# A change to a kernel

A Trainium2 kernel in Tile. Each change is traced through the code before it is run; then its result is given, and at the end why.

## The inputs

From the reference program:

~~~python
D_MODEL = 2048
BATCH = 1
SEQ = 256
DEPTH = 2
N_META = 16
D_MIX = 2 * D_MODEL
EPS = 1e-6
POOL_WIDTH = D_MIX // 4
POOL_WINDOWS = (2, 4, 8, 16)
POOL_GROUP = POOL_WIDTH // 4
SSD_WIDTH = D_MIX // 2
SSD_HEADDIM = 64
SSD_HEADS = SSD_WIDTH // SSD_HEADDIM
SSD_GROUPS = 4
SSD_STATE = 128
SSD_CONV = 4
SSD_CHUNK = 128
SSD_CONV_DIM = SSD_WIDTH + 2 * SSD_GROUPS * SSD_STATE
ATTN_WIDTH = D_MIX // 4
ATTN_HEADDIM = 128
ATTN_HEADS = ATTN_WIDTH // ATTN_HEADDIM
ATTN_KV_HEADS = 2
IDX_HEADS = 16
IDX_HEADDIM = 64
INDEX_TOPK = 256
Q_BLOCK = 128
ROPE_THETA = 500000.0
ROPE_FRACTION = 4
SPLIT_SIZES = (POOL_WIDTH, POOL_WIDTH,
               SSD_WIDTH, SSD_CONV_DIM, SSD_HEADS,
               ATTN_HEADS * ATTN_HEADDIM,
               ATTN_KV_HEADS * ATTN_HEADDIM,
               ATTN_KV_HEADS * ATTN_HEADDIM,
               ATTN_WIDTH,
               IDX_HEADS * IDX_HEADDIM, IDX_HEADDIM, IDX_HEADS)
D_IN = sum(SPLIT_SIZES)
_drawn_inputs = setup_inputs
def setup_inputs(seed: int = 0) -> dict:
    key = jax.random.key(seed)
    ks = jax.random.split(key, 14)
    f = jnp.float32
    x = jax.random.normal(ks[0], (BATCH, SEQ, D_MODEL), f)
    meta_tokens = jax.random.normal(ks[1], (N_META, D_MODEL), f)
    pre_norm_w = 1.0 + 0.1 * jax.random.normal(ks[2], (DEPTH, D_MODEL), f)
    post_norm_w = 1.0 + 0.1 * jax.random.normal(ks[3], (DEPTH, D_MODEL), f)
    w_in = jax.random.normal(ks[4], (DEPTH, D_MODEL, D_IN), f) * D_MODEL ** -0.5
    pool_w = jax.random.normal(ks[5], (DEPTH, len(POOL_WINDOWS), POOL_GROUP, POOL_GROUP), f) * POOL_GROUP ** -0.5
    pool_scale = 1.0 + 0.1 * jax.random.normal(ks[6], (DEPTH, POOL_WIDTH), f)
    conv_w = jax.random.normal(ks[7], (DEPTH, SSD_CONV, SSD_CONV_DIM), f) * SSD_CONV ** -0.5
    conv_b = 0.01 * jax.random.normal(ks[8], (DEPTH, SSD_CONV_DIM), f)
    dt0 = jnp.exp(jax.random.uniform(ks[9], (DEPTH, SSD_HEADS), f)
                  * (math.log(0.1) - math.log(0.001)) + math.log(0.001))
    dt_bias = dt0 + jnp.log(-jnp.expm1(-dt0))
    a_log = jnp.log(jax.random.uniform(ks[10], (DEPTH, SSD_HEADS), f, minval=1.0, maxval=16.0))
    d_skip = 1.0 + 0.1 * jax.random.normal(ks[11], (DEPTH, SSD_HEADS), f)
    ssd_norm_w = 1.0 + 0.1 * jax.random.normal(ks[12], (DEPTH, SSD_WIDTH), f)
    w_out = jax.random.normal(ks[13], (DEPTH, D_MIX, D_MODEL), f) * D_MIX ** -0.5
    return {'x': x, 'meta_tokens': meta_tokens, 'pre_norm_w': pre_norm_w, 'post_norm_w': post_norm_w,
            'w_in': w_in, 'pool_w': pool_w, 'pool_scale': pool_scale, 'conv_w': conv_w, 'conv_b': conv_b,
            'dt_bias': dt_bias, 'a_log': a_log, 'd_skip': d_skip, 'ssd_norm_w': ssd_norm_w, 'w_out': w_out}
def setup_inputs(seed=0):
    import zlib
    import numpy as np
    out = dict(_drawn_inputs(seed))
    spreads = {}
    factors = {'conv_b': 4.119}
    for name, (base, spread) in spreads.items():
        noise = np.random.default_rng([zlib.crc32(name.encode()), seed]).standard_normal(out[name].shape)
        drawn = base * np.exp(spread * noise) if base else spread * noise
        out[name] = __import__('jax').numpy.asarray(drawn.astype(out[name].dtype))
    for name, factor in factors.items():
        out[name] = (out[name] * factor).astype(out[name].dtype)
    return out
~~~

## The kernel

This version passes the check below. Parts that the changes do not touch are left out, as marked.

~~~python
import math
from contextlib import ExitStack
import numpy as np
import concourse.bass as bass
import concourse.tile as tile
from concourse import mybir
from concourse._compat import with_exitstack
F32 = mybir.dt.float32
F32R = mybir.dt.float32r
AF = mybir.ActivationFunctionType
OP = mybir.AluOpType
AX = mybir.AxisListType
PSUM = bass.MemoryType.PSUM
DRAM = bass.MemoryType.DRAM
P = 128
T = 272
NM = 16
DM = 2048
EPS = 1e-6
NEG = -1.0e30
SEG = ((16, 144, 0, 144), (144, 272, 144, 416))
NCONV = 24
PRE, POST, CW, CB, NW, PSC, DSK = 0, 16, 32, 128, 152, 168, 176
NPAR = 192
class Plan:
    def __init__(self):
# ... lines 27 to 30 left out
        b = []
        def add(kind, i, s0, s1=None):
            s1 = s0 + P if s1 is None else s1
            b.append((kind, i, (s0, s1)))
        for i in range(4):
# ... lines 36 to 52 left out
        for _, _, ss in b:
            for s in ss:
                cols.append(np.arange(s, s + P))
        self.cols = np.concatenate(cols)
PLAN = Plan()
QSIDE = ("iq", "q", "ag", "z", "pg")
RAWB, HIB = 5, 6
UPDG = (3, 5, 7)
SQV = (3, 6)
PVW = (2, 2, 2, 3)
IQW = 3
NWV = (0,1)
I32 = mybir.dt.int32
RSQ = float(0x5F3759DF)
@with_exitstack
def hybrid(ctx: ExitStack, tc: tile.TileContext, I, out, dbg=None, layers=2):
    nc = tc.nc
    dbg = dbg or {}
    const = ctx.enter_context(tc.tile_pool(name="const", bufs=1))
    slots = ctx.enter_context(tc.tile_pool(name="slots", bufs=1))
    wraw = ctx.enter_context(tc.tile_pool(name="wraw", bufs=RAWB))
    wsp = ctx.enter_context(tc.tile_pool(name="wsp", bufs=HIB))
    pr = ctx.enter_context(tc.tile_pool(name="pr", bufs=9))
    wk = ctx.enter_context(tc.tile_pool(name="wk", bufs=1))
    sm = ctx.enter_context(tc.tile_pool(name="sm", bufs=2))
    psg = ctx.enter_context(tc.tile_pool(name="psg", bufs=2, space=PSUM))
    psa = ctx.enter_context(tc.tile_pool(name="psa", bufs=4, space=PSUM))
    dram = ctx.enter_context(tc.tile_pool(name="dram", bufs=1, space=DRAM))
    ctx.enter_context(tc.manual_schedule())
    V, A, G, TE = nc.vector, nc.scalar, nc.gpsimd, nc.tensor
    def pair(name):
        return pr.tile([P, 2, T], F32, name=name, tag="pair")
    def aux(name):
        return psa.tile([P, 512], F32, name=name, tag="a")
    def dump(name, ap):
        if name in dbg:
            nc.gpsimd.dma_start(dbg[name], ap)
    def bc(ap, shape):
        return ap.to_broadcast(shape)
    gens = []
    def spawn(g, delay=0):
        gens.append([delay, g])
    def tick():
        for e in list(gens):
            if e[0] > 0:
                e[0] -= 1
                continue
            try:
                e[0] = (next(e[1]) or 1) - 1
            except StopIteration:
                gens.remove(e)
    blocks = PLAN.blocks
    nblk = len(blocks)
    NLEAD = 2
# ... lines 107 to 114 left out
    while j < len(seq):
        n = 1 + NLEAD if seq[j][0] == "m" else 1
        hseq += [(j + i, h) for h in range(2) for i in range(n)]
        j += n
# ... lines 119 to 121 left out
    def load(upto):
        while lpos[0] < min(upto, len(seq)):
            kind, l, b, q = seq[lpos[0]]
            n = P if kind == "m" else 256
            src = {"m": I["wm"], "i": I["wi"], "o": I["wo"]}[kind]
            src = src[l, q] if kind == "m" else src[l, b, q]
            r = wraw.tile([P, 4, n], F32, name=f"wr{lpos[0]}", tag="wr")
            nc.sync.dma_start(r, src)
            raws[lpos[0]] = r
            lpos[0] += 1
    def split(j):
        while hpos[0] < min(j, len(hseq)):
# ... lines 134 to 137 left out
            hi = wsp.tile([P, 2, r.shape[2]], F32R, name=f"wh{i}", tag="wh", bufs=HIB)
            A.copy(hi, r[:, 2 * h:2 * h + 2])
            his[i] = hi
            hpos[0] += 1
        while opos[0] < min(j - 1, len(hseq)):
# ... lines 143 to 145 left out
            lo = wsp.tile([P, 2, r.shape[2]], F32R, name=f"wl{i}", tag="wl", bufs=HIB - 1)
            V.tensor_tensor(lo, r[:, 2 * h:2 * h + 2], his[i].bitcast(F32), op=OP.subtract)
            los[i] = lo
            if h:
                raws.pop(w)
            opos[0] += 1
    def gemm_h(outs, u, half, c0, first, last):
        split(cur[0] + HIB)
        hi, lo = his.pop(cur[0]), los.pop(cur[0])
        cur[0] += 1
        for c, o in enumerate(outs):
            o = o[:, c0:T]
            for k2 in range(2):
                k = 2 * half + k2
                w_h, w_l = hi[:, k2, c * P:(c + 1) * P], lo[:, k2, c * P:(c + 1) * P]
                TE.matmul(o, w_h, u[:, 0, k, c0:T], start=first and k == 0, stop=False)
                TE.matmul(o, w_h, u[:, 1, k, c0:T], start=False, stop=False)
                TE.matmul(o, w_l, u[:, 0, k, c0:T], start=False, stop=last and k == 3)
    def gemm_q(outs, u, c0, first, last):
        for half in range(2):
            gemm_h(outs, u, half, c0, first, last)
    def gemm_t(outs, m, first, last):
        for half in range(2):
            split(cur[0] + HIB)
            hi, lo = his.pop(cur[0]), los.pop(cur[0])
            cur[0] += 1
            for b, o in enumerate(outs):
                for k2 in range(2):
                    k = 2 * half + k2
                    m_h, m_l = (m[:, i, k, NM + b * P:NM + (b + 1) * P] for i in range(2))
                    TE.matmul(o, m_h, hi[:, k2], start=first and k == 0, stop=False)
                    TE.matmul(o, m_l, hi[:, k2], start=False, stop=False)
                    TE.matmul(o, m_h, lo[:, k2], start=False, stop=last and k == 3)
    def newton(E, y, v, t):
        E.tensor_scalar(y.bitcast(I32), v.bitcast(I32), -0.5, RSQ, op0=OP.mult, op1=OP.add)
        for _ in range(3):
            E.tensor_tensor(t, y, y, op=OP.mult)
            if E is V:
                E.scalar_tensor_tensor(t, t, -0.5, v, op0=OP.mult, op1=OP.mult)
                E.scalar_tensor_tensor(y, t, 1.5, y, op0=OP.add, op1=OP.mult)
            else:
                E.tensor_tensor(t, t, v, op=OP.mult)
                E.tensor_scalar(t, t, -0.5, 1.5, op0=OP.mult, op1=OP.add)
                E.tensor_tensor(y, y, t, op=OP.mult)
    warm = const.tile([P, 1], F32, name="warm")
    V.memset(warm, 0.0)
    A.activation(warm, warm, AF.Copy)
    par = const.tile([P, 2, NPAR], F32, name="par")
    hs = [slots.tile([P, 8, T], F32, name=f"x{i}", tag=f"S{4 + i}") for i in range(2)]
    def load_x(eng, i, k):
        eng.dma_start(hs[i // 2][:, 4 * (i % 2) + k:4 * (i % 2) + k + 2], I["xT"][i, :, k:k + 2])
    load_x(nc.sync, 0, 0)
    nc.sync.dma_start(par, I["par"])
# ... lines 199 to 201 left out
    for i in range(1, 4):
        load_x(nc.sync, i, 0)
        load_x(nc.sync, i, 2)
        load(min(RAWB, 3 + i))
    xpad = []
    for i in range(2):
        t = const.tile([P, 2, 16 + T], F32, name=f"xpad{i}")
        G.memset(t[:, :, 0:16], 0.0)
        xpad.append(t)
    ikz = const.tile([P, 2, T], F32, name="ikz")
    G.memset(ikz, 0.0)
    cst = const.tile([P, 3, P], F32, name="cst")
    ident, ones, tri = cst[:, 0], cst[:, 1], cst[:, 2]
    dtc = const.tile([P, 2, 2, 32], F32, name="dtc")
    pfix = const.tile([P, 4, 16], F32, name="pfix")
    xpi = [0]
    def next_xpad():
        xpi[0] ^= 1
        return xpad[xpi[0]]
    h1d = dram.tile([4, P, 4, T], F32, name="h1d", tag="h1d")
    SHQ = [i ^ 16 for i in range(32)]
    SHI = [(i ^ 8) if i < 16 else i for i in range(32)]
    NB = (16, P, P)
    TB = ((0, 16), (16, 144), (144, 272))
    def layer(L, hs):
        t0 = 0 if L == 0 else NM
        last = L == layers - 1
        TQ = T - t0
        pa = par[:, L]
        if L == 0:
            SU, SA, SS, SP_ = (0, 1, 2, 3), (4, 5), (6, 7, 8, 9), (10, 11)
        else:
            SU, SA, SS, SP_ = (4, 5, 6, 7), (8, 9), (0, 1, 2, 3), (10, 11)
        SO, SR = (SU[0], SU[1]), (SU[2], SU[3])
        done = set()
        def until(key):
            while key not in done:
                yield 1
        us = [slots.tile([P, 2, 4, T], F32R, name=f"u{L}_{i}", tag=f"S{SU[i]}") for i in range(4)]
        acc = wk.tile([P, 2, T], F32, name="acc", tag="H")
        def hsl(i):
            return hs[i // 2][:, 4 * (i % 2):4 * (i % 2) + 4]
        def make_u(i, k0, k1):
            h, u = hsl(i), us[i]
            for k in range(k0, k1):
                pw = pa[:, PRE + 4 * i + k:PRE + 4 * i + k + 1]
                A.activation(u[:, 0, k], h[:, k], AF.Copy, scale=pw)
                V.scalar_tensor_tensor(u[:, 1, k], h[:, k], pw, u[:, 0, k].bitcast(F32),
                                       op0=OP.mult, op1=OP.subtract)
        def feed(p):
            make_u(p // 2, 2 * (p % 2), 2 * (p % 2) + 2)
        def square_u(p):
            s = acc if p == 0 else pair(f"sq{L}_{p}")
            A.activation(s, hs[p // 4][:, 2 * (p % 4):2 * (p % 4) + 2], AF.Square)
            if p:
                (V if p in SQV else G).tensor_tensor(acc, acc, s, op=OP.add)
        def g_r():
            for i in range(4):
# ... lines 260 to 263 left out
                if L:
                    nc.sync.dma_start(h1d[i], hsl(i))
                yield 1
            G.tensor_tensor(acc[:, 0], acc[:, 0], acc[:, 1], op=OP.add)
            yield 1
            ps = aux("psr")
            TE.matmul(ps[:, :T], ones, acc[:, 0], start=True, stop=True)
            v = acc[:, 0]
            V.tensor_scalar(v, ps[:, :T], 1.0 / DM, EPS, op0=OP.mult, op1=OP.add)
            newton(NWE[L], r, v, acc[:, 1])
            dump(f"r{L}", r)
            for i in (2, 3):
                G.tensor_tensor(rope[:, i], rope[:, i], r, op=OP.mult)
            done.add("r")
            yield 4
            for i in (0, 1):
                G.tensor_tensor(rope[:, i], rope[:, i], r, op=OP.mult)
        r = wk.tile([P, T], F32, name=f"r{L}", tag="r")
        rope = wk.tile([P, 4, T], F32, name=f"rope{L}", tag="rope")
        scm = wk.tile([P, 1088], F32, name="scm", tag="yg")
        sc, mb = scm[:, 0:416], scm[:, 432:864]
        kvt = wk.tile([P, 1536], F32, name="kvt", tag="xdt")
        kT = kvt[:, 0:544].rearrange("p (c t) -> p c t", c=2)
        vS = kvt[:, 544:544 + 768].rearrange("p (b d) -> p b d", b=3)
        def early():
            nc.gpsimd.dma_start(rope, I["rope"])
            if L == 0:
                nc.gpsimd.dma_start(dtc, I["dtc"])
                nc.gpsimd.dma_start(pfix, I["pfix"])
            nc.gpsimd.dma_start(mb, I["mask"])
            G.memset(vS[:, 0], 0.0)
        def rope_v(dst, ps, nch, c0, idx):
            b = 2 if idx else 0
            n = T - c0
            t = pair("ropet")
            for i, p_ in enumerate(ps if isinstance(ps, list) else [ps[:, :nch]]):
                p_ = p_[:, None, :] if isinstance(ps, list) else p_
                m = p_.shape[1]
                V.stream_shuffle(t[:, i:i + m, c0:T], p_[:, :, c0:T], SHI if idx else SHQ)
                V.tensor_tensor(dst[:, i:i + m, c0:T], p_[:, :, c0:T], bc(rope[:, b:b + 1, c0:T], [P, m, n]), op=OP.mult)
            G.tensor_tensor(t[:, :nch, c0:T], t[:, :nch, c0:T], bc(rope[:, b + 1:b + 2, c0:T], [P, nch, n]), op=OP.mult)
            G.tensor_tensor(dst[:, :nch, c0:T], dst[:, :nch, c0:T], t[:, :nch, c0:T], op=OP.add)
        def dump_m(name, ap):
            if name in dbg:
                nc.gpsimd.dma_start(dbg[name][:, :, t0:], ap[:, :, t0:])
        def evac_r(dst, ps, nch, c0):
            V.tensor_tensor(dst, ps[:, :nch, c0:T], bc(r[:, None, c0:T], [P, nch, T - c0]), op=OP.mult)
        iw = wk.tile([P, 2, 16], F32, name="iw", tag="iw")
        dt = wk.tile([P, 3, 32], F32, name="dt", tag="dt")
        cs = wk.tile([P, 3, 32], F32, name="cs", tag="cs")
        wd = wk.tile([P, 2, 32], F32, name="wd", tag="wd")
        dec = wk.tile([P, 32], F32, name="dec", tag="dec")
        csd = dram.tile([32, T], F32, name=f"csd{L}", tag=f"csd{L}")
        def post_misc(ps):
            yield from until("r")
            ps3 = ps[:, None, :]
            mt = pair("mt")
            V.tensor_tensor(mt[0:64, 0], ps[0:64, :T], r[0:64], op=OP.mult)
            ikp = pair("ikp")
            rope_v(ikp, ps3, 1, 0, True)
            G.tensor_copy(ikz[64:128, 1], ikp[64:128, 0])
            yield 1
            ptr = aux("ptr")
            pv_ = ptr[:, 0:144].rearrange("p (b c) -> p b c", b=3)
            for b, (s0, s1) in enumerate(TB):
                TE.transpose(pv_[0:s1 - s0, b], mt[0:48, 0, s0:s1], ident[0:48, 0:48])
            dx = sm.tile([P, 3, 48], F32, name="dx", tag="dx", bufs=1)
            G.memset(dx, 0.0)
            G.dma_start(ikz[0:64, 0], ikp[64:128, 0])
            yield 1
            done.add("ik")
            V.tensor_copy(dx[0:16, 0], pv_[0:16, 0])
            V.tensor_copy(dx[:, 1:3], pv_[:, 1:3])
            V.tensor_scalar(iw, dx[:, 1:3, 32:48], 2.0 ** -5, None, op0=OP.mult)
            done.add("iw")
            def st(name):
                return sm.tile([P, 3, 32], F32, name=name, tag=name, bufs=1)
            x_, n_, w_, z_, z2, p_ = (st(s) for s in ("sx", "sn", "sw", "sz", "sz2", "sp"))
            ae = sm.tile([P, 1, 32], F32, name="ae", tag="ae", bufs=1)
            V.tensor_tensor(x_, dx[:, :, 0:32], bc(dtc[:, L, 0:1], [P, 3, 32]), op=OP.add)
            V.scalar_tensor_tensor(n_, x_, -1.0, x_, op0=OP.mult, op1=OP.min)
            A.activation(w_, n_, AF.Exp)
            A.activation(ae[:, 0], dtc[:, L, 1], AF.Exp)
            yield 1
            V.tensor_scalar(n_, w_, 2.0, None, op0=OP.add)
            V.reciprocal(z_, n_)
            V.tensor_tensor(z_, z_, w_, op=OP.mult)
            V.tensor_tensor(z2, z_, z_, op=OP.mult)
            V.tensor_scalar(p_, z2, 1.0 / 17, None, op0=OP.mult)
            for c in (15, 13, 11):
                V.scalar_tensor_tensor(p_, p_, 1.0 / c, z2, op0=OP.add, op1=OP.mult)
            yield 1
            for c in (9, 7, 5, 3):
                V.scalar_tensor_tensor(p_, p_, 1.0 / c, z2, op0=OP.add, op1=OP.mult)
            V.scalar_tensor_tensor(p_, p_, 1.0, z_, op0=OP.add, op1=OP.mult)
            V.tensor_scalar(n_, x_, 0.0, None, op0=OP.max)
            V.scalar_tensor_tensor(dt, p_, 2.0, n_, op0=OP.mult, op1=OP.add)
            da = st("sda")
            V.scalar_tensor_tensor(da, dt, -1.0, bc(ae, [P, 3, 32]), op0=OP.mult, op1=OP.mult)
            yield 1
            pcs = aux("pcs")
            for b in range(3):
                n = NB[b]
                TE.matmul(pcs[0:n, 32 * b:32 * b + 32], tri[0:n, 0:n], da[0:n, b], start=True, stop=True)
            for b in range(2):
                n = NB[b]
                TE.matmul(pcs[:, 96 + 32 * b:128 + 32 * b], ones[0:n, :], da[0:n, b], start=True, stop=True)
            pct = aux("pct")
            for b, (s0, s1) in enumerate(TB):
                n = s1 - s0
                TE.matmul(pct[0:32, s0:s1], da[0:n, b], tri[0:n, 0:n], start=True, stop=True)
            yield 1
            V.tensor_copy(cs[0:16, 0], pcs[0:16, 0:32])
            V.tensor_copy(cs[:, 1:3], pcs[:, 32:96].rearrange("p (b h) -> p b h", b=2))
            V.tensor_tensor(wd[0:16, 0], pcs[0:16, 96:128], cs[0:16, 0], op=OP.subtract)
            V.tensor_tensor(wd[:, 1], pcs[:, 128:160], cs[:, 1], op=OP.subtract)
            A.activation(wd[0:16, 0], wd[0:16, 0], AF.Exp)
            A.activation(wd[:, 1], wd[:, 1], AF.Exp)
            A.activation(dec, pcs[:, 128:160], AF.Exp)
            cst_ = pr.tile([32, T], F32, name="csT", tag="pair")
# ... lines 384 to 389 left out
        mixA = [slots.tile([P, 2, 4, T], F32R, name=f"mixA{L}_{i}", tag=f"S{s}") for i, s in enumerate(SA)]
        mixS, mixP = [None] * 4, []
        def mix_out(mix, f, c0, n):
            m, c = mix
            A.copy(m[:, 0, c:c + n, c0:T], f)
            V.tensor_tensor(m[:, 1, c:c + n, c0:T], f, m[:, 0, c:c + n, c0:T].bitcast(F32), op=OP.subtract)
        def post_iq(i, ps):
            yield from until("r")
            qr = pair("iqr")
            rope_v(qr, ps, 2, t0, True)
            done.add(("ev", "iq", i))
            yield IQW if i == 0 else 2
            yield from until(("ev", "iq", 2))
            yield from until("ik")
            yield from until("iw")
            if i:
                yield from until(f"iq{i - 1}")
            pend = None
            for c in range(3):
                if c < 2:
                    pq = aux("pq1")
                    TE.matmul(pq[:, 0:288].rearrange("p (c s) -> p c s", c=2), qr[:, c, 16:144], ikz[:, :, 0:144],
                              start=True, stop=True)
                    s1 = pair("s1")[:, :, 0:144]
                    A.activation(s1, pq[:, 0:288].rearrange("p (c s) -> p c s", c=2), AF.Relu)
                    s2 = pair("s2")
                    for j in range(2):
                        pq2 = aux("pq2")
                        TE.matmul(pq2[:, 0:T], qr[:, c, 144:272], ikz[:, j], start=True, stop=True)
                        A.activation(s2[:, j], pq2[:, 0:T], AF.Relu)
                if pend is not None:
                    h0, p1, p2 = pend
                    for j in range(2):
                        for b, s in ((0, p1), (1, p2)):
                            _, _, m0, m1 = SEG[b]
                            w = iw[:, b, h0 + j:h0 + j + 1]
                            if h0 + j == 0:
                                V.tensor_scalar(sc[:, m0:m1], s[:, j], w, None, op0=OP.mult)
                            else:
                                V.scalar_tensor_tensor(sc[:, m0:m1], s[:, j], w, sc[:, m0:m1],
                                                       op0=OP.mult, op1=OP.add)
# ... lines 431 to 435 left out
            if i == 3:
                dump(f"sc{L}", sc)
                V.tensor_tensor(sc, sc, mb[:, 0:416], op=OP.add)
                for it in range(8):
                    for _, _, m0, m1 in SEG:
                        m8 = sm.tile([P, 8], F32, name="m8", tag="m8", bufs=4)
# ... lines 442 to 448 left out
        def post_k(i, ps):
            rope_v(kT, ps, 2, 0, False)
            done.add(("ev", "k", i))
            yield 2
            done.add("k")
        def post_v(i, ps):
            vt = pair("vt")
            evac_r(vt, ps, 2, 0)
            done.add(("ev", "v", i))
# ... lines 458 to 460 left out
            for c in range(2):
                TE.transpose(pv2[0:16, c * P:c * P + P], vt[:, c, 0:16], ident)
                for b in range(2):
                    TE.transpose(pv[:, b * 256 + c * P:b * 256 + c * P + P], vt[:, c, 16 + P * b:16 + P * b + P], ident)
            A.copy(vS[0:16, 0], pv2[0:16, 0:256])
            A.copy(vS[:, 1:3], pv.rearrange("p (b d) -> p b d", b=2))
            done.add("v")
        att = {}
        pti = [0]
        pTs = []
        def head(i, c, qr, ot):
            kv = (2 * i + c) // 4
            lg = pr.tile([P, 432], F32, name="lg", tag="pair")
            pl = aux("pl")
            TE.matmul(pl[:, 0:144], qr[:, c, 16:144], kT[:, kv, 0:144], start=True, stop=True)
            TE.matmul(pl[:, 144:416], qr[:, c, 144:272], kT[:, kv], start=True, stop=True)
            segs = [(0, 144, P), (144, 416, P)]
            if t0 == 0:
                TE.matmul(pl[0:16, 416:432], qr[:, c, 0:16], kT[:, kv, 0:16], start=True, stop=True)
                segs.append((416, 432, 16))
            SC = 128.0 ** -0.5
# ... lines 482 to 485 left out
            nm = [sm.tile([P, 1], F32, name="nm", tag=f"nm{j}") for j in range(len(segs))]
            su = [sm.tile([P, 1], F32, name="su", tag=f"su{j}") for j in range(len(segs))]
            for j, (a0, a1, n) in enumerate(segs):
                V.tensor_reduce(nm[j][0:n], lg[0:n, a0:a1], op=OP.max, axis=AX.X, negate=True)
            yield 1
            for j, (a0, a1, n) in enumerate(segs):
                A.activation(lg[0:n, a0:a1], lg[0:n, a0:a1], AF.Exp, bias=nm[j][0:n], accum_out=su[j][0:n])
            yield 1
            for j, (a0, a1, n) in enumerate(segs):
                V.reciprocal(nm[j][0:n], su[j][0:n])
                G.tensor_scalar(lg[0:n, a0:a1], lg[0:n, a0:a1], nm[j][0:n], None, op0=OP.mult)
            yield 2
            pt1 = aux("pt1")
# ... lines 499 to 506 left out
            if not pTs:
                for tag in ("xdd", "H"):
                    t = wk.tile([P, 656], F32, name="pT", tag=tag)
# ... lines 510 to 512 left out
            pT = pTs[pti[0]]
            A.copy(pT[0:16, t0:T], pt1[0:16, t0:T])
            A.copy(pT[:, T:656], pt2[:, 0:384])
            yield 1
            o = aux("po")
            vh = vS[:, :, kv * P:(kv + 1) * P]
            TE.matmul(o[:, t0:144], vh[:, 0], pT[:, t0:144], start=True, stop=False)
            TE.matmul(o[:, 16:144], vh[:, 1], pT[:, 272:400], start=False, stop=True)
            TE.matmul(o[:, 144:272], vh[:, 0], pT[:, 144:272], start=True, stop=False)
# ... lines 522 to 526 left out
        def post_q(i, ps):
            qr = pair("qr")
            rope_v(qr, ps, 2, t0, False)
            done.add(("ev", "q", i))
            ot = pair("ot")
            att[i] = ot
            yield 2
            for s in ("k", "v", "mb"):
                yield from until(s)
            h0, h1 = head(i, 0, qr, ot), head(i, 1, qr, ot)
            spawn(h0)
            spawn(h1, 2)
        def gate(ps, c0, key):
            g_ = pair("gate")
            evac_r(g_[:, :, c0:T], ps, 2, c0)
            done.add(("ev",) + key)
            yield 1
            A.activation(g_[:, :, c0:T], g_[:, :, c0:T], AF.Silu)
            yield 1
            return g_
        def post_ag(i, ps):
            g_ = yield from gate(ps, t0, ("ag", i))
            yield 1
            for c in range(2):
                yield from until(f"o{i}_{c}")
            ot = att.pop(i)
            G.tensor_tensor(g_[:, :, t0:T], g_[:, :, t0:T], ot[:, :, t0:T], op=OP.mult)
            yield 1
            dump_m(f"mixA{L}_{i}", g_)
            mix_out((mixA[i // 2], 2 * (i % 2)), g_[:, :, t0:T], t0, 2)
            done.add(f"mixA{i}")
# ... lines 558 to 571 left out
        def post_xs(i, ps):
# ... lines 573 to 577 left out
            if j == 0:
# ... lines 579 to 585 left out
                s["xdt"] = wk.tile([P, 3, 8, 64], F32, name="xdt", tag="xdt")
                s["xdd"] = wk.tile([P, 2, 8, 64], F32, name="xdd", tag="xdd")
                G.memset(s["xdd"][:, 0], 0.0)
                s["csb"] = slots.tile([P, 8, T], F32, name="csb", tag=f"S{SP_[0]}")
                nc.gpsimd.dma_start(s["csb"], csd[8 * g:8 * g + 8].rearrange("h t -> (h t)").partition_broadcast(P)
                                    .rearrange("p (h t) -> p h t", h=8))
                s["yg"] = wk.tile([P, 4, T], F32, name="yg", tag="yg")
# ... lines 593 to 620 left out
        def post_BC(g, ps):
            s = sd[g]
            x = pair("BC")
            bt = wk.tile([P, 2, P], F32, name="bt", tag="bt")
# ... lines 625 to 639 left out
            if t0 == 0:
                TE.matmul(pc[0:16, 256:272], bT[:, 0:16], cT[:, 0:16], start=True, stop=True)
            A.copy(bt[0:16, 0], pb[0:16, 0:P])
            A.copy(bt[:, 1], pb[:, P:2 * P])
            cbm = wk.tile([P, T], F32, name="cbm", tag="cbm")
            V.tensor_tensor(cbm[:, 16:].rearrange("p (b l) -> p b l", b=2),
                            pc[:, 0:256].rearrange("p (b l) -> p b l", b=2), bc(tri[:, None], [P, 2, P]), op=OP.mult)
            if t0 == 0:
                V.tensor_tensor(cbm[0:16, 0:16], pc[0:16, 256:272], tri[0:16, 0:16], op=OP.mult)
            for j in range(2):
                yield from until(f"xdd{g}_{j}")
            yield 1
            H = wk.tile([P, 2, 8, 64], F32, name="H", tag="H")
            s["H"] = H
            xdd = s["xdd"]
            p0 = aux("pst0")
            TE.matmul(p0, bt[:, 0], xdd[:, 0].rearrange("p h d -> p (h d)"), start=True, stop=True)
            p1 = aux("pst1")
            TE.matmul(p1, bt[:, 1], xdd[:, 1].rearrange("p h d -> p (h d)"), start=True, stop=True)
            A.copy(H[:, 0].rearrange("p h d -> p (h d)"), p0)
            G.tensor_tensor(H[:, 1], H[:, 0], bc(dec[:, 8 * g:8 * g + 8].unsqueeze(2), [P, 8, 64]), op=OP.mult)
            csb = s["csb"]
            M = slots.tile([P, 8, T], F32, name="M", tag=f"S{SP_[1]}")
            s["M"] = M
            for c in range(4):
                spawn(decay(g, c, M, csb, cbm, cT), c)
            yield 1
            V.tensor_tensor(H[:, 1].rearrange("p h d -> p (h d)"), H[:, 1].rearrange("p h d -> p (h d)"), p1, op=OP.add)
        def decay(g, c, M, csb, cbm, cT):
            hh = slice(2 * c, 2 * c + 2)
            for h in range(2 * c, 2 * c + 2):
                hg = 8 * g + h
                for b in range(2):
                    sl = slice(16 + b * P, 144 + b * P)
                    V.tensor_scalar(M[:, h, sl], csb[:, h, sl], cs[:, 1 + b, hg:hg + 1], 0.0,
                                    op0=OP.subtract, op1=OP.min)
                if t0 == 0:
                    V.tensor_scalar(M[0:16, h, 0:16], csb[0:16, h, 0:16], cs[0:16, 0, hg:hg + 1], 0.0,
                                    op0=OP.subtract, op1=OP.min)
            yield 1
            A.activation(M[:, hh, 16:], M[:, hh, 16:], AF.Exp)
# ... lines 681 to 683 left out
            yield 1
            G.tensor_tensor(M[:, hh, 16:], M[:, hh, 16:], bc(cbm[:, None, 16:], [P, 2, 256]), op=OP.mult)
            if t0 == 0:
                G.tensor_tensor(M[0:16, hh, 0:16], M[0:16, hh, 0:16], bc(cbm[0:16, None, 0:16], [16, 2, 16]),
                                op=OP.mult)
            V.tensor_tensor(csb[:, hh, 16:], csb[:, hh, 16:], bc(cT[:, None, 16:], [P, 2, 256]), op=OP.mult)
            done.add(f"M{g}_{c}")
        def ssd_y(g, c):
# ... lines 692 to 694 left out
            if t0 == 0:
                for j in range(2):
                    h = 2 * c + j
                    TE.matmul(py[64 * j:64 * j + 64, 0:16], xdt[0:16, 0, h], M[0:16, h, 0:16], start=True, stop=True)
            for b in range(2):
                sl = slice(16 + b * P, 144 + b * P)
                for j in range(2):
                    h = 2 * c + j
                    TE.matmul(py[64 * j:64 * j + 64, sl], xdt[:, 1 + b, h], M[:, h, sl], start=True, stop=False)
                for j in range(2):
                    h = 2 * c + j
                    TE.matmul(py[64 * j:64 * j + 64, sl], H[:, b, h], csb[:, h, sl], start=False, stop=True)
            V.scalar_tensor_tensor(s["yg"][:, c, t0:], s["x"][c // 2][:, c % 2, t0:],
                                   pa[:, DSK + 4 * g + c:DSK + 4 * g + c + 1], py[:, t0:T], op0=OP.mult, op1=OP.add)
        def post_z(i, ps):
            g, j = i // 2, i % 2
# ... lines 711 to 721 left out
            V.tensor_tensor(ysl, ysl, zg[:, :, t0:T], op=OP.mult)
            q = pair("ysq")
            A.activation(q[:, :, t0:], ysl, AF.Square)
            G.tensor_tensor(q[:, 0, t0:], q[:, 0, t0:], q[:, 1, t0:], op=OP.add)
# ... lines 726 to 730 left out
            yield from until(f"q{g}")
            G.tensor_tensor(q[:, 0, t0:], q[:, 0, t0:], s["q"][:, 0, t0:], op=OP.add)
            yield 2
            pn = aux("pn")
            TE.matmul(pn[:, t0:T], ones, q[:, 0, t0:], start=True, stop=True)
            yield 1
            v = s["q"][:, 0, t0:]
            V.tensor_scalar(v, pn[:, t0:T], 1.0 / 512, EPS, op0=OP.mult, op1=OP.add)
            rg = q[:, 0, t0:]
            newton(G, rg, v, q[:, 1, t0:])
            yield 3
            for c in range(4):
                V.scalar_tensor_tensor(yg[:, c, t0:], yg[:, c, t0:], pa[:, NW + 4 * g + c:NW + 4 * g + c + 1], rg,
                                       op0=OP.mult, op1=OP.mult)
            dump_m(f"mixS{L}_{g}", yg)
            m = slots.tile([P, 2, 4, T], F32R, name=f"mixS{L}_{g}", tag=f"S{SS[g]}")
            mixS[g] = m
            yield 1
            mix_out((m, 0), yg[:, :, t0:], t0, 4)
            done.add(f"mixS{g}")
        pl_, plw = {}, {}
        def load_plw(i):
            plw[i] = sm.tile([P, 2, 256], F32, name="plw", tag="plw", bufs=1)
            nc.sync.dma_start(plw[i], I["plw"][L, i])
        def post_pv(i, ps):
# ... lines 756 to 763 left out
            while d < w:
                lo = 16 - (w - 2 * d)
                nx = wk.tile([P, 2, 16 + T], F32, name="pw", tag="xdt" if d in (1, 4) else "xdd")
# ... lines 767 to 769 left out
            yield PVW[i]
            y = pair("py_")
            V.scalar_tensor_tensor(y, src[:, :, 16:], 1.0 / w, x[:, :, 16:], op0=OP.mult, op1=OP.subtract)
            yield 1
            o_ = []
# ... lines 775 to 780 left out
        def post_pg(i, ps):
            g_ = yield from gate(ps, t0, ("pg", i))
            if i == 0:
                for s in SP_:
                    mixP.append(slots.tile([P, 2, 4, T], F32R, name=f"mixP{L}_{s}", tag=f"S{s}"))
            while i not in pl_:
                yield 1
            for c in range(2):
                V.scalar_tensor_tensor(g_[:, c, t0:], pl_[i][c][:, t0:T], pa[:, PSC + 2 * i + c:PSC + 2 * i + c + 1],
                                       g_[:, c, t0:], op0=OP.mult, op1=OP.mult)
            if i < 3:
# ... lines 792 to 797 left out
        def banks(ps):
            return ps if isinstance(ps, list) else [ps[:, c] for c in range(2)]
        lead = [psg.tile([P, 2, 512], F32, name=f"g{L}iq{b}", tag="g") for b in range(2)]
        pm = aux(f"gm{L}")
        spawn(g_r())
        def upd(p):
            if L:
                updates[L - 1](p)
                done.add(f"upd{p}")
# ... lines 807 to 834 left out
        for kind, i, _ in blocks[NLEAD:]:
            c0 = t0 if kind in QSIDE else 0
            if (kind, i) == ("iq", 2):
                ps = [aux(f"g{L}iq2_{c}") for c in range(2)]
            else:
# ... lines 840 to 842 left out
                ps = psg.tile([P, 2, 512], F32, name=f"g{L}{kind}{i}", tag="g")
# ... lines 844 to 853 left out
        ot = [slots.tile([P, 8, T], F32, name=f"o{L}_{i}", tag=f"S{s}") for i, s in enumerate(SO)]
        res = [slots.tile([P, 8, T], F32, name=f"res{L}_{i}", tag=f"S{s}") for i, s in enumerate(SR)]
        acc = wk.tile([P, 2, T], F32, name="acc", tag="H")
        fin = {}
        def post_o(b, ps):
            o = ot[b // 4][:, 2 * (b % 4):2 * (b % 4) + 2]
            s = acc if b == 0 else pair("osq")
            A.activation(s[:, :, t0:], ps[:, :, t0:T], AF.Square)
            for c in range(2):
                V.tensor_scalar(o[:, c, t0:], ps[:, c, t0:T], pa[:, POST + 2 * b + c:POST + 2 * b + c + 1], None,
                                op0=OP.mult)
            if b == 7:
                fin["s"] = s
                return
            yield 1
            if b:
                G.tensor_tensor(acc[:, :, t0:], acc[:, :, t0:], s[:, :, t0:], op=OP.add)
            if b == 1:
                for i in range(4):
                    src = I["xT"][i] if L == 0 else h1d[i]
                    nc.sync.dma_start(res[i // 2][:, 4 * (i % 2):4 * (i % 2) + 4, t0:], src[:, :, t0:])
            if b == 6:
                G.tensor_tensor(acc[:, 0, t0:], acc[:, 0, t0:], acc[:, 1, t0:], op=OP.add)
                yield 3
                fin["pn"] = aux("pno")
                TE.matmul(fin["pn"][:, t0:T], ones, acc[:, 0, t0:], start=True, stop=False)
        for b in range(8):
            ps = psg.tile([P, 2, 512], F32, name=f"go{L}{b}", tag="g")
# ... lines 882 to 889 left out
                    tick()
        while gens:
            tick()
        pn, s = fin["pn"], fin["s"]
        for k in range(2):
            TE.matmul(pn[:, t0:T], ones, s[:, k, t0:], start=False, stop=(k == 1))
        v = acc[:, 0, t0:]
        r2 = wk.tile([P, T], F32, name=f"r2{L}", tag="r")[:, t0:]
        V.tensor_scalar(v, pn[:, t0:T], 1.0 / DM, EPS, op0=OP.mult, op1=OP.add)
        newton(V, r2, v, s[:, 0, t0:])
        def upd(p):
            o = ot[p // 4][:, 2 * (p % 4):2 * (p % 4) + 2, t0:]
            h = res[p // 4][:, 2 * (p % 4):2 * (p % 4) + 2, t0:]
            E = G if p in UPDG else V
            E.tensor_tensor(o, o, bc(r2[:, None], [P, 2, TQ]), op=OP.mult)
            E.tensor_tensor(o, o, h, op=OP.add)
        if last:
            for p in (0, 1, 3, 2, 5, 4, 7, 6):
                upd(p)
            for i in range(4):
                full = ot[i // 2][:, 4 * (i % 2):4 * (i % 2) + 4]
                nc.sync.dma_start(out[i], full[:, :, NM:])
        updates[L] = upd
        return ot
    updates = {}
    NWE = {i: (V if i in NWV else G) for i in range(2)}
    h = hs
    for L in range(layers):
        h = layer(L, h)
def _pack(inputs):
    f = np.float32
    g = {k: np.asarray(v) for k, v in inputs.items()}
    def tiles(v):
        return np.swapaxes(v.reshape(2, -1, P), 1, 2)
    h = np.concatenate([g["meta_tokens"], g["x"][0]], axis=0)
# ... lines 925 to 940 left out
    par = par.transpose(1, 0, 2)
    dtc = np.broadcast_to(np.stack([g["dt_bias"], g["a_log"]], axis=1)[None], (P, 2, 2, 32))
    pwr = g["post_norm_w"][1:2]
    plw = g["pool_w"].reshape(2, 4, 2, P, 256).transpose(0, 1, 3, 2, 4)
    cst = np.stack([np.eye(P), np.ones((P, P)), np.triu(np.ones((P, P)))], axis=1).astype(f)
    t = np.arange(16)
    pfix = np.stack([(2 << i) / np.minimum(t + 1, 2 << i) for i in range(4)]).astype(f)
    pfix = np.broadcast_to(pfix[None], (P, 4, 16))
    s = np.arange(T)
    i = np.arange(P)
    m1 = np.where(s[None, :144] <= 16 + i[:, None], 0, NEG)
    m2 = np.where(s[None, :] <= 144 + i[:, None], 0, NEG)
    m0 = np.where(s[None, :16] <= i[:, None], 0, NEG)
    mask = np.concatenate([m1, m2, m0], axis=1).astype(f)
    def rope(half, d):
        inv = np.power(f(500000.0), -(np.arange(half, dtype=f) * f(2.0) / f(2 * half)))
        ang = s.astype(f)[:, None] * inv[None, :]
        c, sn = np.cos(ang).T, np.sin(ang).T
        co, si = np.ones((d, T), f), np.zeros((d, T), f)
        co[:half], co[half:2 * half] = c, c
        si[:half], si[half:2 * half] = -sn, sn
        return np.tile(co, (P // d, 1)), np.tile(si, (P // d, 1))
    rp = np.stack(rope(16, 128) + rope(8, 64), axis=1).astype(f)
# ... lines 964 to 966 left out
def kernel(**inputs):
    import concourse.bacc as _bacc
    from concourse.bass_utils import run_bass_kernel_spmd as _run
    arrays = _pack(inputs)
    nc = _bacc.Bacc("TRN2", target_bir_lowering=False, num_devices=1)
    aps = {k: nc.dram_tensor(k, v.shape, F32, kind="ExternalInput").ap() for k, v in arrays.items()}
    out = nc.dram_tensor("outT", (4, P, 4, T - NM), F32, kind="ExternalOutput").ap()
    with tile.TileContext(nc) as tc:
        hybrid(tc, aps, out)
    r = _run(nc, [arrays], core_ids=[0])
    o = r.results[0]["outT"]
    return np.ascontiguousarray(o.transpose(3, 0, 2, 1).reshape(T - NM, DM))[None]
~~~

## The check

Each version is built for the chip and then run in the instruction-level simulator with its race detector on. The run must end, and the outputs must be finite and agree with the reference within bounds. A version can fail by a data race, a semaphore race, a deadlock, NaN or inf, wrong values, a read of memory that it has not written, or a refusal by the build. The simulator fills memory that was never written with NaN and refuses most reads of bytes that still belong to an earlier tile. Tile gives a tile its slot at its first write; tiles of one tag take their slots in the order in which the code first writes them, while other ready work may be reordered; a deadlock over slots is found when the kernel is built.

## Change 1, to the kernel above

~~~diff
--- before.py
+++ after.py
@@ -60,10 +60,11 @@
 UPDG = (3, 5, 7)
 SQV = (3, 6)
 PVW = (2, 2, 2, 3)
-IQW = 3
-NWV = (0,1)
+IQW = 2
 I32 = mybir.dt.int32
-RSQ = float(0x5F3759DF)
+RSQ = float(0x5F1FFFF9)
+K1, K2 = 0.703952253, 2.38924456
+KF = 0.375 * K1
 @with_exitstack
 def hybrid(ctx: ExitStack, tc: tile.TileContext, I, out, dbg=None, layers=2):
     nc = tc.nc
@@ -176,17 +177,26 @@
                     TE.matmul(o, m_h, hi[:, k2], start=first and k == 0, stop=False)
                     TE.matmul(o, m_l, hi[:, k2], start=False, stop=False)
                     TE.matmul(o, m_h, lo[:, k2], start=False, stop=last and k == 3)
-    def newton(E, y, v, t):
+    def rsqrt(E, y, v, t):
         E.tensor_scalar(y.bitcast(I32), v.bitcast(I32), -0.5, RSQ, op0=OP.mult, op1=OP.add)
-        for _ in range(3):
+        E.tensor_tensor(t, y, y, op=OP.mult)
+        if E is V:
+            E.scalar_tensor_tensor(t, t, -1.0, v, op0=OP.mult, op1=OP.mult)
+            E.scalar_tensor_tensor(y, t, K2, y, op0=OP.add, op1=OP.mult)
             E.tensor_tensor(t, y, y, op=OP.mult)
-            if E is V:
-                E.scalar_tensor_tensor(t, t, -0.5, v, op0=OP.mult, op1=OP.mult)
-                E.scalar_tensor_tensor(y, t, 1.5, y, op0=OP.add, op1=OP.mult)
-            else:
-                E.tensor_tensor(t, t, v, op=OP.mult)
-                E.tensor_scalar(t, t, -0.5, 1.5, op0=OP.mult, op1=OP.add)
-                E.tensor_tensor(y, y, t, op=OP.mult)
+            E.scalar_tensor_tensor(v, t, K1 * K1, v, op0=OP.mult, op1=OP.mult)
+            E.scalar_tensor_tensor(t, v, -10.0 / 3, v, op0=OP.add, op1=OP.mult)
+            E.scalar_tensor_tensor(y, t, 5.0, y, op0=OP.add, op1=OP.mult)
+        else:
+            E.tensor_tensor(t, t, v, op=OP.mult)
+            E.tensor_scalar(t, t, -1.0, K2, op0=OP.mult, op1=OP.add)
+            E.tensor_tensor(y, y, t, op=OP.mult)
+            E.tensor_tensor(t, y, y, op=OP.mult)
+            E.tensor_tensor(v, t, v, op=OP.mult)
+            E.tensor_scalar(t, v, K1 ** 4, -10.0 / 3 * K1 * K1, op0=OP.mult, op1=OP.add)
+            E.tensor_tensor(t, t, v, op=OP.mult)
+            E.tensor_scalar(t, t, KF, 5.0 * KF, op0=OP.mult, op1=OP.add)
+            E.tensor_tensor(y, y, t, op=OP.mult)
     warm = const.tile([P, 1], F32, name="warm")
     V.memset(warm, 0.0)
     A.activation(warm, warm, AF.Copy)
@@ -208,8 +218,10 @@
         t = const.tile([P, 2, 16 + T], F32, name=f"xpad{i}")
         G.memset(t[:, :, 0:16], 0.0)
         xpad.append(t)
-    ikz = const.tile([P, 2, T], F32, name="ikz")
-    G.memset(ikz, 0.0)
+    ikh = const.tile([P, 2, T], F32R, name="ikh")
+    ikl = const.tile([P, 2, T], F32R, name="ikl")
+    G.memset(ikh, 0.0)
+    G.memset(ikl, 0.0)
     cst = const.tile([P, 3, P], F32, name="cst")
     ident, ones, tri = cst[:, 0], cst[:, 1], cst[:, 2]
     dtc = const.tile([P, 2, 2, 32], F32, name="dtc")
@@ -270,7 +282,7 @@
             TE.matmul(ps[:, :T], ones, acc[:, 0], start=True, stop=True)
             v = acc[:, 0]
             V.tensor_scalar(v, ps[:, :T], 1.0 / DM, EPS, op0=OP.mult, op1=OP.add)
-            newton(NWE[L], r, v, acc[:, 1])
+            rsqrt(G, r, v, acc[:, 1])
             dump(f"r{L}", r)
             for i in (2, 3):
                 G.tensor_tensor(rope[:, i], rope[:, i], r, op=OP.mult)
@@ -321,21 +333,27 @@
             V.tensor_tensor(mt[0:64, 0], ps[0:64, :T], r[0:64], op=OP.mult)
             ikp = pair("ikp")
             rope_v(ikp, ps3, 1, 0, True)
-            G.tensor_copy(ikz[64:128, 1], ikp[64:128, 0])
-            yield 1
+            yield 1
+            A.copy(ikh[64:128, 1], ikp[64:128, 0])
             ptr = aux("ptr")
             pv_ = ptr[:, 0:144].rearrange("p (b c) -> p b c", b=3)
             for b, (s0, s1) in enumerate(TB):
                 TE.transpose(pv_[0:s1 - s0, b], mt[0:48, 0, s0:s1], ident[0:48, 0:48])
             dx = sm.tile([P, 3, 48], F32, name="dx", tag="dx", bufs=1)
             G.memset(dx, 0.0)
-            G.dma_start(ikz[0:64, 0], ikp[64:128, 0])
-            yield 1
+            G.dma_start(ikp[0:64, 1], ikp[64:128, 0])
+            yield 1
+            G.tensor_tensor(ikl[64:128, 1], ikp[64:128, 0], ikh[64:128, 1].bitcast(F32), op=OP.subtract)
+            yield 1
+            A.copy(ikh[0:64, 0], ikp[0:64, 1])
+            yield 1
+            V.tensor_tensor(ikl[0:64, 0], ikp[0:64, 1], ikh[0:64, 0].bitcast(F32), op=OP.subtract)
             done.add("ik")
             V.tensor_copy(dx[0:16, 0], pv_[0:16, 0])
             V.tensor_copy(dx[:, 1:3], pv_[:, 1:3])
             V.tensor_scalar(iw, dx[:, 1:3, 32:48], 2.0 ** -5, None, op0=OP.mult)
             done.add("iw")
+            yield 16
             def st(name):
                 return sm.tile([P, 3, 32], F32, name=name, tag=name, bufs=1)
             x_, n_, w_, z_, z2, p_ = (st(s) for s in ("sx", "sn", "sw", "sz", "sz2", "sp"))
@@ -360,6 +378,7 @@
             V.scalar_tensor_tensor(dt, p_, 2.0, n_, op0=OP.mult, op1=OP.add)
             da = st("sda")
             V.scalar_tensor_tensor(da, dt, -1.0, bc(ae, [P, 3, 32]), op0=OP.mult, op1=OP.mult)
+            yield 1
             yield 1
             pcs = aux("pcs")
             for b in range(3):
@@ -398,7 +417,13 @@
             qr = pair("iqr")
             rope_v(qr, ps, 2, t0, True)
             done.add(("ev", "iq", i))
-            yield IQW if i == 0 else 2
+            yield 2
+            qh = pr.tile([P, 2, T], F32R, name="iqh", tag="pair")
+            A.copy(qh[:, :, t0:], qr[:, :, t0:])
+            yield 1
+            ql = pr.tile([P, 2, T], F32R, name="iql", tag="pair")
+            G.tensor_tensor(ql[:, :, t0:], qr[:, :, t0:], qh[:, :, t0:].bitcast(F32), op=OP.subtract)
+            yield IQW if i == 0 else 1
             yield from until(("ev", "iq", 2))
             yield from until("ik")
             yield from until("iw")
@@ -407,15 +432,18 @@
             pend = None
             for c in range(3):
                 if c < 2:
+                    parts = ((qh, ikh), (qh, ikl), (ql, ikh))
                     pq = aux("pq1")
-                    TE.matmul(pq[:, 0:288].rearrange("p (c s) -> p c s", c=2), qr[:, c, 16:144], ikz[:, :, 0:144],
-                              start=True, stop=True)
+                    for n, (q_, k_) in enumerate(parts):
+                        TE.matmul(pq[:, 0:288].rearrange("p (c s) -> p c s", c=2), q_[:, c, 16:144], k_[:, :, 0:144],
+                                  start=n == 0, stop=n == 2)
                     s1 = pair("s1")[:, :, 0:144]
                     A.activation(s1, pq[:, 0:288].rearrange("p (c s) -> p c s", c=2), AF.Relu)
                     s2 = pair("s2")
                     for j in range(2):
                         pq2 = aux("pq2")
-                        TE.matmul(pq2[:, 0:T], qr[:, c, 144:272], ikz[:, j], start=True, stop=True)
+                        for n, (q_, k_) in enumerate(parts):
+                            TE.matmul(pq2[:, 0:T], q_[:, c, 144:272], k_[:, j], start=n == 0, stop=n == 2)
                         A.activation(s2[:, j], pq2[:, 0:T], AF.Relu)
                 if pend is not None:
                     h0, p1, p2 = pend
@@ -737,7 +765,7 @@
             v = s["q"][:, 0, t0:]
             V.tensor_scalar(v, pn[:, t0:T], 1.0 / 512, EPS, op0=OP.mult, op1=OP.add)
             rg = q[:, 0, t0:]
-            newton(G, rg, v, q[:, 1, t0:])
+            rsqrt(G, rg, v, q[:, 1, t0:])
             yield 3
             for c in range(4):
                 V.scalar_tensor_tensor(yg[:, c, t0:], yg[:, c, t0:], pa[:, NW + 4 * g + c:NW + 4 * g + c + 1], rg,
@@ -860,8 +888,8 @@
             s = acc if b == 0 else pair("osq")
             A.activation(s[:, :, t0:], ps[:, :, t0:T], AF.Square)
             for c in range(2):
-                V.tensor_scalar(o[:, c, t0:], ps[:, c, t0:T], pa[:, POST + 2 * b + c:POST + 2 * b + c + 1], None,
-                                op0=OP.mult)
+                V.tensor_scalar(o[:, c, t0:], ps[:, c, t0:T], pa[:, POST + 2 * b + c:POST + 2 * b + c + 1], KF,
+                                op0=OP.mult, op1=OP.mult)
             if b == 7:
                 fin["s"] = s
                 return
@@ -896,7 +924,7 @@
         v = acc[:, 0, t0:]
         r2 = wk.tile([P, T], F32, name=f"r2{L}", tag="r")[:, t0:]
         V.tensor_scalar(v, pn[:, t0:T], 1.0 / DM, EPS, op0=OP.mult, op1=OP.add)
-        newton(V, r2, v, s[:, 0, t0:])
+        rsqrt(V, r2, v, s[:, 0, t0:])
         def upd(p):
             o = ot[p // 4][:, 2 * (p % 4):2 * (p % 4) + 2, t0:]
             h = res[p // 4][:, 2 * (p % 4):2 * (p % 4) + 2, t0:]
@@ -912,7 +940,6 @@
         updates[L] = upd
         return ot
     updates = {}
-    NWE = {i: (V if i in NWV else G) for i in range(2)}
     h = hs
     for L in range(layers):
         h = layer(L, h)
~~~

### Trace

1. Hunks in order.
 - Constants: `IQW` 3→2, `NWV` dropped, new `RSQ`, `K1`, `K2`, `KF`.
 - `newton` becomes `rsqrt`, with one modified step and one third-order step; it also overwrites `v`.
 - `ikz` becomes `ikh` and `ikl`, both F32R `[P,2,T]` in `const`.
 - `g_r`: the reciprocal root moves from V to G.
 - `post_misc`: hi/lo split of the index key, more yields, `yield 16`, one extra `yield 1`.
 - `post_iq`: `iqh` and `iql` in tag "pair" (9 slots); three matmuls per product.
 - `post_z` and the final norm call `rsqrt`.
 - `post_o` multiplies by `KF`.
 - `NWE` is removed.

2. Are any removed names still read? `newton` had three calls in the printed lines (`g_r`, `post_z`, final) and all three are replaced. `NWE` was used only in `g_r`, and `NWV` only in the line that defines `NWE`. The printed readers of `ikz` are in `post_misc` and `post_iq`, all rewritten. `K1`, `K2` and `KF` are module level, defined before `hybrid`.

3. Does the V branch compute the root? Let y0 be the seed.
 - `t = -y0²·v`, then `y = (t+K2)·y0`, call it y1. The intended first estimate is K1·y1.
 - `v = y1²·K1²·v = e`, close to 1.
 - `t = (e-10/3)·e`, and `y = (e²-10e/3+5)·y1`.
 - The third-order step is K1·y1·(15-10e+3e²)/8 = K1·y1·0.375·(5-10e/3+e²).

 V's result therefore lacks exactly `KF = 0.375*K1`, and the only V call is the final norm. There `upd` does `o*r2`, and `post_o` has already put `KF` into every `o`. The sum of squares is taken from `ps`, not from `o`, so the factor does not enter the norm. The factor appears once.

4. Does the G branch include the factor?
 - `v = y1²·v = f`, with e = K1²f.
 - `t = K1⁴f-(10/3)K1²`, times f gives e²-10e/3.
 - `t*KF+5*KF`, times y1 gives the full result.

 Its callers `g_r` and `post_z` use it unscaled, which matches.

5. Is the seed accurate? The immediate is fp32, so 0x5F1FFFF9 rounds to 0x5F200000, 7 units of the bit pattern away. The integer-to-fp32 conversion loses tens of units. Both are small beside 2^23 units per binade. At v=1 the pattern 0x3F800000 halves to 0x1FC00000, so the seed is 0x3F600000 = 0.875. Then y1 = 0.875·(2.38924-0.765625) = 1.42067, and K1·y1 = 1.00008. The cubic step leaves an error near 1e-12 before rounding. The result is at fp32 level.

6. Does overwriting `v` harm a later reader? In `g_r`, `v` is `acc[:,0]` and `acc[:,1]` is scratch; nothing printed reads that sum again. In `post_z`, `v` is `s["q"][:,0]`, whose sum has already gone through `pn`. In the final norm `v` is `acc[:,0]`, used up by `pn`. `y`, `v` and `t` are separate views in all three calls.

7. Is G legal for `r`? `v`, `r` and `acc[:,1]` are in SBUF. The PSUM read stays on V: `V.tensor_scalar(v, ps[:, :T], ...)`. The Trainium skill's PSUM page bars GpSimd from PSUM, and none of the new G operands (`ikl`, `ikp`, `ikh`, `ql`, `qr`, `qh`) is there. Tile orders the engine crossings.

8. Who writes the key halves before the matmuls?
 - Memsets zero all of `ikh` and `ikl`.
 - `A.copy(ikh[64:128, 1], ikp[64:128, 0])`, then G writes `ikl[64:128,1]`.
 - `G.dma_start(ikp[0:64, 1], ikp[64:128, 0])` writes a part of `ikp` that `rope_v(ikp, ps3, 1, 0, True)` leaves alone, since that call touches channel 0.
 - `A.copy(ikh[0:64, 0], ikp[0:64, 1])` and the V subtraction follow.

 `done.add("ik")` comes after all of these in code order, and `post_iq` waits on it. Quarters `[0:64,1]` and `[64:128,0]` stay zero in both layers. The second layer writes the same regions, and Tile tracks those write-after-read pairs.

9. Partition starts: G's two inputs both start at 64, V's both at 0. The VectorE hazard with inputs in different quadrants does not arise.

10. The three matmuls: `start=n == 0, stop=n == 2` into one bank. `pq` is 288 columns and `pq2` is 272, both under 512. Output regions are identical across the three, so accumulation is well formed. The products are hi·hi, hi·lo and lo·hi, the scheme of `gemm_h`; the dropped lo·lo term is tiny. Both operands are F32R in every pair. The F32R writes by A and V have counterparts in `make_u`. G writing F32R, through `G.memset` and the `ql` subtraction, is new; the Trainium skill does not say it is barred.

11. In layer 1, `qh[:, :, t0:]` starts at 16. The stationary slices are 16:144 and 144:272, so nothing unwritten is read.

12. Do the "pair" slots suffice? `qr` dies when `ql` is written; `qh` and `ql` live to the end of c=1.
 - Suppose iq0 begins just after iq2 is evacuated. At c=1 the live tiles are qh0, ql0, qh1, ql1, qr2 and two sets of s1/s2: 9 of 9.
 - qh2 comes from iq2's generator after `yield 2`. iq0 was spawned earlier, so its c=1 step comes first if the hidden yield is 1, and by then qh0 and ql0 are finished.
 - For iq1: qh1, ql1, qh2, ql2, qr3 and four score tiles are again 9.

 `mt` and `ikp` had their last reads before "ik". Is a tenth possible? If iq2's split is finished before iq0 starts, qh0..ql2 are 6, and with s1, s2 twice the count is 10. The blocked s2 write on A then needs V's reads of the older pair, and these depend only on earlier A writes. That is a stall, not a cycle, unless the builder keeps strict code order across engines. Block order and the yields at 431-435 are left out, so the margin cannot be proved.

13. Does `yield 16` let a consumer of `dt`, `cs`, `dec` or `csd` come first in code? The readers are in `post_xs`, `post_BC` and `decay`; lines 384-389 and 573-585 are left out, so any key waited on is unseen. `xdt` shares its tag with `kvt`, and `xdd` with `pT`, so the SSD blocks come after the attention blocks have used those slots. That leaves many ticks beyond the delay. No early read is shown.

14. PSUM tag "a" has 4 slots. `pcs` and `pct` now fall later, possibly beside iq or head work. Their consumers are V and A instructions that need only matmuls already issued, so a blocked matmul is released without a cycle on the printed lines.

15. Weighing: the arithmetic closes, each new byte has a writer, and the operands are in reachable memory. The riskiest new access is the first write of the `iqh`/`iql`/score tiles in tag "pair", where a slot deadlock is possible. The release of qh0 and ql0 by the c=1 matmuls, with V's reads independent of the waiting write, closes it as far as the code is printed. The delayed `dt` chain is the second risk. The forecast is a pass.

Verdict before the run: it passes the check (chance of passing: 69 in 100).

### Result

The version was refused by the build.

~~~text
AssertionError: memset: ap has dtype dt.float32r, which MEMSET cannot write (the compiler back end fails NEFF generation with NCC_IXCG864, an ISA check); memset a float32 bitcast of the access pattern instead, ap.bitcast(dt.float32), which fills it with the constant's float32 bits (a float32r matmul truncates the low 12 mantissa bits of whatever the tile holds)
  line 1002, in kernel: hybrid(tc, aps, out)
  line 223, in hybrid: G.memset(ikh, 0.0)
~~~

## Trying a fix

The message says that MEMSET cannot write float32r and that the build stopped at line 223, `G.memset(ikh, 0.0)`, reached from line 1002. Before the change the zeroed tile was `ikz`, declared F32, so its memset was legal. The change declares `ikh` and `ikl` as F32R and passes both tiles to `G.memset` unchanged; step 10 noted that access as new but did not rule it out. `G.memset(ikl, 0.0)` would be refused next. The zeros must stay, because the matmuls read quarters `[0:64, 1]` and `[64:128, 0]`, which nothing else writes. A repair can write them through a float32 view and keep the tiles F32R for the matmuls. Zero bits are the same in both dtypes. The other printed memsets write F32 tiles.

~~~diff
--- before.py
+++ after.py
@@ -221,6 +221,6 @@
     ikh = const.tile([P, 2, T], F32R, name="ikh")
     ikl = const.tile([P, 2, T], F32R, name="ikl")
-    G.memset(ikh, 0.0)
-    G.memset(ikl, 0.0)
+    G.memset(ikh.bitcast(F32), 0.0)
+    G.memset(ikl.bitcast(F32), 0.0)
     cst = const.tile([P, 3, P], F32, name="cst")
     ident, ones, tri = cst[:, 0], cst[:, 1], cst[:, 2]
~~~

Both memsets now write a float32 view, the form the message asks for, and `his[i].bitcast(F32)` already applies the same call to a whole tile. The zeros have no low mantissa bits to lose. No tile, slot or byte is added. What remains was hidden by the early stop: GpSimd subtractions with F32R outputs, and the nine "pair" slots, where the left-out lines keep a deadlock possible. A pass is more likely than not. Chance of passing: 77 in 100.

The patched version was refused by the build.

~~~text
ValueError: Not enough space for pool "sm" with 5.8125 kb per partition, max_allocated=0 in MemoryType.SB. There was 5.3125 kb per partition left
  Pool allocated at kernel.py:78
  line 1002, in kernel: hybrid(tc, aps, out)
~~~

### A second try, on top of the first

The first fault is gone; a second that it hid now shows. Pool "sm" needs 5.8125 kb per partition and finds 5.3125 kb, so it is 0.5 kb (512 bytes) short. The change replaced one `[P, 2, T]` constant with `ikh` and `ikl`; each takes 2·272·4 = 2176 bytes, so 2.125 kb more went to "const". Before that, 7.4375 kb was left. The seven `st` tiles take 384 bytes each. A repair must free 512 bytes while keeping both key halves. `w_` is last read by `V.tensor_tensor(z_, z_, w_, op=OP.mult)`, before `z2` is written, and `z2` is last read before `da` is written. One tile can serve all three, which frees 768 bytes and leaves the `pair` count alone.

~~~diff
--- before.py
+++ after.py
@@ -357,5 +357,6 @@
             def st(name):
                 return sm.tile([P, 3, 32], F32, name=name, tag=name, bufs=1)
-            x_, n_, w_, z_, z2, p_ = (st(s) for s in ("sx", "sn", "sw", "sz", "sz2", "sp"))
+            x_, n_, w_, z_, p_ = (st(s) for s in ("sx", "sn", "sw", "sz", "sp"))
+            z2 = da = w_
             ae = sm.tile([P, 1, 32], F32, name="ae", tag="ae", bufs=1)
             V.tensor_tensor(x_, dx[:, :, 0:32], bc(dtc[:, L, 0:1], [P, 3, 32]), op=OP.add)
@@ -377,5 +378,4 @@
             V.tensor_scalar(n_, x_, 0.0, None, op0=OP.max)
             V.scalar_tensor_tensor(dt, p_, 2.0, n_, op0=OP.mult, op1=OP.add)
-            da = st("sda")
             V.scalar_tensor_tensor(da, dt, -1.0, bc(ae, [P, 3, 32]), op0=OP.mult, op1=OP.mult)
             yield 1
~~~

The request falls from 5952 to 5184 bytes, that is 5.0625 kb against 5.3125 kb, and "sm" is the last SBUF pool in the printed list. Each reuse writes the whole tile after the last read of its old value, and Tile orders those accesses. What stays open is a "pair" slot deadlock and the later `dt` chain, whose readers partly lie in left-out lines. A pass remains more likely than not. Chance of passing: 74 in 100.

The patched version passed the check.

The pass confirms both edits together; the patched version was not run on a chip. The first edit was also run alone and cleared the dtype refusal. The patch cures both faults and keeps all that the change set out to do. The next layer's `Exp` into `w_` now also waits for the matmuls that read `da`, but it already came after them: its input is computed from the first layer's output, which those matmuls feed.

## Why change 1 failed

The rule comes from the first message: a fill has to name an operand of a dtype that MEMSET can write, whatever dtype the tile has for its matmuls. Before the change the dtype of `ikz`, F32, protected the line. The second rule is that the pools share each partition, so a tile added to "const" comes out of what "sm" can still take. The single key tile had left room enough.

On a chip. The build refuses this version, so no program exists and nothing reaches a chip.

The trace in hindsight. Step 10 went wrong. It names the very line, "G writing F32R, through `G.memset` and the `ql` subtraction, is new", and then treats both as allowed. Step 8 also counted "Memsets zero all of `ikh` and `ikl`" as done writers without testing the operand's dtype. The F32R writes in `make_u`, which step 10 leaned on, and in `split` are activations, copies and tensor operations; every memset in the printed passing code fills an F32 tile (`warm`, `xpad`, `ikz`, `dx`, `vS[:, 0]`, `s["xdd"][:, 0]`). That left memset as the one new kind of F32R write without a precedent on any engine, which the printed code showed. The `ql` subtraction was a weaker doubt: the patched version leaves it as it was and passed.

The trace also never totals SBUF. Step 1 lists the two `const` tiles, step 12 counts the slots of "pair" and step 14 those of PSUM, but no step asks whether the added tile fits. The printed lines give its size.

Step 15 ranked the first writes in tag "pair" as the riskiest new access and left both the memsets and the space out of the weighing. Step 12's slot risk and step 13's delay of the `dt` chain were not faults in the patched version, which changes neither the key and query splits nor `yield 16`.

To carry over. When a change gives a tile the dtype F32R, check each instruction that writes it, fills included, against the dtypes that instruction may write: MEMSET cannot write F32R (a float32 bitcast served here), though copies, activations and tensor operations write F32R here. When a change adds a slot to an SBUF pool or makes one larger, total the bytes per partition over all SBUF pools.
